# A change to a kernel

A Trainium2 kernel in raw Bass. Each change is traced through the code before it is run; then its result is given, and at the end why.

## The inputs

From the reference program:

~~~python
D_MODEL = 1024
BATCH = 1
SEQ = 128
DEPTH = 2
DEC_BATCH = 1
DEC_SEQ = 512
PAST_LEN = 128
GRID_W = 64
HEAD_DIM = 64
H_NA = 6
H_DN = 4
H_DF = 6
W_NA = H_NA * HEAD_DIM
W_DN = H_DN * HEAD_DIM
W_DF = H_DF * HEAD_DIM
DF_QK = HEAD_DIM // 2
WIN_R = 8
WIN_C = 16
QCB = 16
KCB = 32
CONV_K = 5
CHUNK = 64
Q_BLOCK = 128
D_FF = 2816
N_EXPERTS = 8
TOP_K = 2
MOE_FF = 1408
N_DENSE = (DEPTH + 1) // 2
N_MOE = DEPTH // 2
ALPHA = (2 * DEPTH) ** 0.25
BETA_INIT = (8 * DEPTH) ** -0.25
LN_EPS = 1e-5
RMS_EPS = 1e-6
ROPE_BASE = 10000.0
NEG_INF = -1e30
PROJ_SIZES = (W_NA, W_NA, W_NA, 3 * W_DN, W_DN, 2 * H_DN, 2 * H_DN, W_DF, W_DF, W_DF)
P_IN = 3 * W_NA + 4 * W_DN + 4 * H_DN + 3 * W_DF
kernel_name = 'hybrid_natten_deltanet_diffattn_step'
~~~

The reference program's inputs, by name, type and shape:

~~~text
x_prompt: float32 [1, 128, 1024]
x_sample: float32 [1, 512, 1024]
cache_na_k: float32 [1, 2, 128, 6, 64]
cache_na_v: float32 [1, 2, 128, 6, 64]
cache_df_k: float32 [1, 2, 128, 6, 64]
cache_df_v: float32 [1, 2, 128, 6, 64]
state_dn: float32 [1, 2, 2, 4, 64, 64]
c: float32 [1, 1024]
c_ctx: float32 [1024]
ada_w: float32 [2, 1024, 6144]
ada_b: float32 [2, 6144]
w_in: float32 [2, 1024, 3344]
conv_dn: float32 [2, 5, 768]
a_log_dn: float32 [2, 2, 4]
dt_bias_dn: float32 [2, 2, 4]
onorm_dn: float32 [2, 64]
rpb_na: float32 [2, 6, 15, 31]
lambda_df: float32 [2, 4, 32]
subln_df: float32 [2, 64]
w_out: float32 [2, 1024, 1024]
ln1_g: float32 [2, 1024]
ln1_b: float32 [2, 1024]
ln2_g: float32 [2, 1024]
ln2_b: float32 [2, 1024]
ffn_w_gate: float32 [1, 1024, 2816]
ffn_w_up: float32 [1, 1024, 2816]
ffn_w_down: float32 [1, 2816, 1024]
router_w: float32 [1, 1024, 8]
router_b: float32 [1, 8]
moe_w_gate: float32 [1, 8, 1024, 1408]
moe_w_up: float32 [1, 8, 1024, 1408]
moe_w_down: float32 [1, 8, 1408, 1024]
~~~

## The kernel

This version passes the check below. Parts that the changes do not touch are left out, as marked.

~~~python
import math
from contextlib import ExitStack
import numpy as np
import concourse.bass as bass
from concourse import mybir
ALU = mybir.AluOpType
ACT = mybir.ActivationFunctionType
F32 = mybir.dt.float32
U32 = mybir.dt.uint32
F32R = mybir.dt.float32r
AX = mybir.AxisListType
P = 128
D = 1024
KD = D // P
TILES = 5
TOK = TILES * P
HALF = TOK // 2
DEPTH = 2
HD = 64
H_NA, H_DN, H_DF = 6, 4, 6
W_NA, W_DN, W_DF = H_NA * HD, H_DN * HD, H_DF * HD
DFQ = HD // 2
GRID_W, ROWS = 64, 8
# ... lines 24 to 29 left out
ITEMS = (TOP_K * TOK - EXPERTS) // P + EXPERTS
# ... lines 31 to 34 left out
M_SLOTS, M_HI = 8, 4
# ... lines 36 to 40 left out
BANK = 512
# ... lines 42 to 45 left out
FEAT_TILES = 18
# ... lines 47 to 49 left out
FIRST_FEAT = ADA_FIRST
FIRST_TOKM = FIRST_FEAT + FEAT_LOADS
SECOND_ADA = FIRST_TOKM + TOKM_LOADS
FIRST_OUT = SECOND_ADA + ADA_LOADS - ADA_FIRST
LOADS = FIRST_OUT + OUT_LOADS
RING = 4
RING_W = 2 * KD * P
# ... lines 57 to 77 left out
PR_CONV = PR_RB + EXPERTS
PR_SC = PR_CONV + 6 * CONV_K
PR_RW = PR_SC + 4
PR_WAB = PR_RW + KD * EXPERTS
PR_ALL = PR_WAB + KD * 16
VT_W = 1040
NA_J = 14
HALF_R2 = 27216
# ... lines 86 to 91 stand in the diff
    c[:, C_ID:C_ID + P] = i == j
    c[:, C_UP:C_UP + P] = i <= j
    c[:, C_LO:C_LO + P] = i >= j
    c[:, C_ONE:C_ONE + P] = 1
    c[:, C_BLK:C_BLK + P] = (i // HD) == (j // HD)
    for m in range(NLEV):
        s = 1 << m
        low = (i // (2 * s) == j // (2 * s)) & (i // s % 2 == 1) & (j // s % 2 == 0)
        for d, mask in enumerate((low, low.T)):
# ... lines 101 to 111 left out
    pos = np.stack([t // GRID_W, t % GRID_W]).astype(np.float32)
    ang = pos[f // (2 * half)] * inv[f % half][:, None]
# ... lines 114 to 137 left out
def build(nc, x_in, cond_in, ada_bias_in, const_in, par_in, ln_in, ada_in, feat_in, tokm_in, out_in,
          unit_in, down_in, moe_gu_in, moe_down_in, zero_in, ctx_na_k, ctx_na_v, ctx_df_k, ctx_df_v, state_in, table_in,
          y_prompt, y_sample, new_na_k, new_na_v, new_df_k, new_df_v, new_state):
    with ExitStack() as ctx:
        arena = ctx.enter_context(nc.sbuf_tensor("arena", [P, KEPT], F32))
# ... lines 143 to 162 left out
        def bank(b, lo=0, hi=BANK):
            return psum[:, b * BANK + lo:b * BANK + hi]
# ... lines 165 to 180 left out
        slot = [ring[:, s * RING_W:(s + 1) * RING_W] for s in range(RING)]
        HTO = twin("input", KD * TOK)
        HT = HTO.rearrange("p (k t) -> p k t", k=KD)
        O = HTO.rearrange("p (t d) -> p t d", t=TILES)
        R12 = twin("stage", FEAT_TILES * TOK + TILES * VT_W + 11700)
        R1 = R12[:, 0:FEAT_TILES * TOK + TILES * VT_W]
        FT = R1[:, 0:FEAT_TILES * TOK].rearrange("p (i t) -> p i t", i=FEAT_TILES)
# ... lines 188 to 193 stand in the diff
        ACC = acc_r.rearrange("p (t d) -> p t d", t=TILES)
        HT_HI = hth_r.rearrange("p (k t) -> p k t", k=KD)
        st_y = hid_lo[:, 0:12 * TILES]
        def hi_at(p, n):
            at = RING_W + RING_W // 2 if p == UNIT_LOADS - 1 else p % 2 * RING_W
            return hi_r[:, at:at + n]
        def words(p):
# ... lines 201 to 220 left out
        kout, rot, sq_b, rs_b, rope_c, sq, rs = parts(early, 2 * W_NA, 2 * 512, TOK, TOK, P + 1024, TOK, TOK)
        squares, norms = (sq, sq_b), (rs, rs_b)
        conv_y = RL[:, 0:2 * TOK]
# ... lines 224 to 229 left out
        TT, bP, bPT, win_mask, sqo, msf, msg = parts(
            R2, H_NA * NA_J * GRID_W, SLOTS * TOK, 2 * TOK, GRID_W, (H_DN + H_DF) * HD, *[TILES * (H_DN + H_DF)] * 2)
        tab = TT.rearrange("p (h j k) -> p h j k", h=H_NA, j=NA_J)
        prob = [bP[:, s * TOK:(s + 1) * TOK] for s in range(SLOTS)]
        probT = [bPT[:, s * TOK:(s + 1) * TOK] for s in range(2)]
        (z, zr, za, sp, gg, beta, eg, tl, cd, egb) = parts(misc, *[TILES * 8] * 10)
# ... lines 236 to 243 left out
        M_HIGH = [m_hi[:, i * RING_W:(i + 1) * RING_W] for i in range(M_HI)]
        M_SLOT = slot + [m_more[:, i * RING_W:(i + 1) * RING_W] for i in range(M_SLOTS - RING)]
# ... lines 246 to 252 left out
        lgT = bPT[0:EXPERTS, 640:640 + TOK]
# ... lines 254 to 265 left out
        s_ln = sem("ln_in")
# ... lines 267 to 271 left out
        s_ctx_na = sem("ctx_na_in")
        s_ctx_df = sem("ctx_df_in")
        s_kv_out = sem("kv_out")
        s_st_out = sem("state_out")
# ... lines 276 to 282 left out
        s_ss = sem("square_sums")
# ... lines 284 to 286 left out
        s_score = sem("scores")
        s_pt = sem("probs_turned")
        s_pv = sem("values_mixed")
# ... lines 290 to 349 left out
        v_link = sem("vec_link")
# ... lines 351 to 363 left out
        v_st = [sem(f"vec_state{d}") for d in range(2)]
# ... lines 365 to 407 left out
        def mixed_before(l, more=0):
            return TILES * l + 1 + more
        def added(U, t=0):
            return ADDS * U + t + ADDED
        def hidden(U, f=0):
            return UF * U + f + 1
        ADA_BLOCKS = [(0, ADA_FIRST)] + [(i, i + ADA_UNIT) for i in range(ADA_FIRST, ADA_LOADS, ADA_UNIT)]
        def s_ada_rows(i):
# ... lines 416 to 424 stand in the diff
        MOVED, CHOSEN, GAPS, PLACED, NAMED, WEIGHED = 1, 2, 3, 4, 5, 6
        def m_load(i, p):
            return ITEM_LOADS * i + p
        def m_words(p):
            return 2 * D if p < ITEM_LOADS - 1 else D
        def m_landed(q):
            return s_ml[q % M_SLOTS], 16 * (q // M_SLOTS + 1)
# ... lines 432 to 443 left out
        for n, (a, b) in enumerate(dn_units[1:], 1):
# ... lines 445 to 447 left out
        first_item, n_items = [], 0
        for t, kind, h in jobs:
            first_item.append(n_items)
            n_items += 1 if kind == "na" else 2
        def query_scale(i):
            return HD ** -0.5 if i < 3 else DFQ ** -0.5 if 12 <= i < 15 else 1.0
        def job_of(it):
# ... lines 455 to 463 stand in the diff
        DN_G = 6
        STATE_LEVEL = 3
        def dn_pe(step, m):
            n = {"lead": 3 * m - 1 if m > 1 else 3, "turn": 3 * m + 3, "follow": 3 * m + 1}[step]
            return n + (m > STATE_LEVEL or (step == "turn" and m == STATE_LEVEL))
        block = ctx.enter_context(nc.Block())
        @block.sync
        def _(sp):
# ... lines 472 to 477 left out
            for l in range(DEPTH):
# ... lines 479 to 499 left out
                sp.dma_start(new_na_k[l], kout[:, 0:W_NA]).then_inc(s_kv_out, 16)
                sp.dma_start(new_df_k[l], kout[:, W_NA:2 * W_NA]).then_inc(s_kv_out, 16)
                sp.dma_start(new_na_v[l], VT[:, 0, 0:W_NA]).then_inc(s_kv_out, 16)
                sp.dma_start(new_df_v[l], VT[:, 0, W_NA:2 * W_NA]).then_inc(s_kv_out, 16)
                for i in range(ADA_FIRST + RING - 1, ADA_LOADS):
                    load(ada_in[l, i], SECOND_ADA + i - ADA_FIRST)
                for i in range(OUT_LOADS - 1):
                    load(out_in[l, i], FIRST_OUT + i)
                for d in range(2):
                    sp.wait_ge(v_st[d], UNITS_DN * l + 1)
                for d in range(2):
                    for h in range(H_DN):
                        r = (h % 2) * HD
                        sp.dma_start(new_state[l, d, h], states[0][r:r + HD, d, h // 2, r:r + HD]).then_inc(s_st_out, 16)
# ... lines 514 to 528 stand in the diff
                if l == 1:
                    sp.wait_ge(s_o, 20 * (l + 1))
                    for p in range(0, M_SLOTS, 2):
                        sp.dma_start(M_SLOT[p], moe_gu_in[0, p]).then_inc(s_ml[p], 16)
                sp.wait_ge(v_x1, TILES * (l + 1))
                sp.dma_start(RL[:, 2 * D:4 * D], ln_in[l, 1]).then_inc(s_ln, 16)
                if l == 1:
                    sp.dma_start(m_const, const_in[:, C_MOE:C_ALL]).then_inc(s_mc, 16)
# ... lines 537 to 580 left out
        def _(pe):
            pe.wait_ge(s_const, 32)
            pe.matmul(bank(7, 0, 8), ident, ident[:, 0:8], start=True, stop=True).then_inc(ring_used, CREDIT)
            for l in range(DEPTH):
                def rows_of(i, banks):
# ... lines 586 to 590 left out
                    for k in range(KD):
                        at = 32 * (k % 4)
                        mm = pe.matmul(bank(banks[i % 2], 0, 256)[at:at + 32],
                                       scond[:, 32 * k:32 * k + 32], w[:, k, :],
                                       start=(k < 4), stop=(k >= 4), tile_position=(0, at))
# ... lines 596 to 603 left out
                def conditioning(lo, hi, banks):
                    for i in range(lo, hi):
# ... lines 606 to 608 left out
                    columns_of(hi - 1, banks)
# ... lines 610 to 623 left out
                for i in range(FEAT_TILES):
# ... lines 625 to 632 left out
                    hi, lo = (r32(w).rearrange("p (i k f) -> p i k f", i=2, k=KD) for w in (proj_hi[n % 2], slot[fixed_slot(FIRST_FEAT + n)]))
                    for k in range(KD):
                        if i == 0:
                            pe.wait_ge(v_htl, 16 * l + k + 1)
                        for m, (w, x) in enumerate(((hi, HT_HI), (hi, HT), (lo, HT_HI))):
                            for g in range(2):
                                mm = pe.matmul(bank(b + g, 0, HALF), w[:, i % 2, k, :], r32(x[:, k, g * HALF:(g + 1) * HALF]),
# ... lines 640 to 644 left out
                for n in range(25):
# ... lines 646 to 655 left out
                    hi, lo = (r32(w).rearrange("p (k f) -> p k f", k=KD) for w in both)
                    for k in range(KD):
                        for m, (x, w) in enumerate(((HT_HI, hi), (HT_HI, lo), (HT, hi))):
# ... lines 659 to 665 left out
                for j, i in enumerate((3, 4, 5, 15, 16, 17)):
                    mm = pe.transpose(bank(6 + j // 4, (j % 4) * P, (j % 4 + 1) * P), FT[:, i, 0:P], ident)
# ... lines 668 to 670 left out
                for r in range(6):
                    pe.matmul(bank(r), perm, FT[:, 12 + r, P:TOK], start=True, stop=True).then_inc(s_rot, 1)
                pe.wait_ge(a_kout, l + 1)
                pe.wait_ge(v_kout, l + 1)
                for j in range(4):
# ... lines 676 to 678 left out
                    for g in range(2):
                        mm = pe.matmul(bank(2 * j + g, 0, HALF), blocks, squares[j % 2][:, g * HALF:(g + 1) * HALF], start=True, stop=True)
                    mm.then_inc(s_ss, 1)
                for t in range(TILES):
                    pe.wait_ge(v_norm, 4 * l + (4 if t > 3 else 4))
                    pe.wait_ge(a_silu, 6 * l + 6)
                    for j in range(4):
                        mm = pe.transpose(bank(t, j * P, (j + 1) * P), FT[:, 8 + j, t * P:(t + 1) * P], ident)
# ... lines 687 to 696 left out
                for n, tiles in enumerate(dn_units):
                    vb, ab, gb = (c * (UNITS_DN * l + n) for c in (DN_V, DN_A, DN_G))
                    for d in range(2):
                        t, b = tiles[d], 4 * d
                        cols = slice(t * P, (t + 1) * P)
                        if n:
                            pe.wait_ge(v_dn[d], vb)
                            pe.wait_ge(v_st[d], UNITS_DN * l + n)
                        for r in (0, 1):
                            rows = slice(r * HD, (r + 1) * HD)
                            for q in range(2):
                                pe.matmul(bank(b + r, q * P, (q + 1) * P), FT[rows, 8 + q, cols],
                                          FT[rows, 8 + q, cols], start=True, stop=True)
                            for q in range(2):
                                pe.matmul(bank(b + r, (2 + q) * P, (3 + q) * P), FT[rows, 8 + q, cols],
                                          FT[rows, 6 + q, cols], start=True, stop=True)
# ... lines 713 to 717 left out
                    if n < UNITS_DN - 1:
# ... lines 719 to 727 left out
                    for m in range(1, NLEV):
# ... lines 729 to 750 left out
                        if m == STATE_LEVEL:
                            if n < UNITS_DN - 1:
# ... lines 753 to 758 left out
                            for d in range(2):
                                cols = slice(tiles[d] * P, (tiles[d] + 1) * P)
                                for q in range(2):
                                    pe.matmul(bank(4 * d + 3, q * P, (q + 1) * P), FT[:, 8 + q, cols], S[:, d, q, :], start=True, stop=True)
                                for q in range(2):
                                    mm = pe.matmul(bank(4 * d + 3, (2 + q) * P, (3 + q) * P), FT[:, 6 + q, cols], S[:, d, q, :],
# ... lines 765 to 782 left out
                for d in range(2):
                    pe.wait_ge(v_dn[d], DN_V * UNITS_DN * (l + 1))
                    pe.wait_ge(v_st[d], UNITS_DN * (l + 1))
                def scores(j):
                    t, kind, h = jobs[j]
                    for i in range(1 if kind == "na" else 2):
                        it = first_item[j] + i
                        b = 2 * (it % 3)
                        if it >= 3:
                            pe.wait_ge(a_exp, n_items * l + it - 2)
                        if kind == "na":
                            rows, qi, ki = slice((h % 2) * HD, (h % 2 + 1) * HD), h // 2, 3 + h // 2
                        else:
                            r = ((h % 2) * 2 + i) * DFQ
                            rows, qi, ki = slice(r, r + DFQ), 12 + h // 2, 15 + h // 2
                        q = FT[rows, qi, t * P:(t + 1) * P]
                        pos = (r, 0) if kind == "df" else ((h % 2) * HD, 0)
                        if t == 0:
                            mm = pe.matmul(bank(b, 0, P), q, FT[rows, ki, 0:P], start=True, stop=True, tile_position=pos)
                        elif kind == "na":
                            pe.wait_ge(s_ctx_na, 32 * (l + 1))
# ... lines 804 to 819 stand in the diff
                    pr = prob[first_item[j] % SLOTS]
                    if kind == "na":
                        pe.wait_ge(a_exp, n_items * l + first_item[j] + 1)
                    else:
                        pe.wait_ge(v_p, JOBS * l + j + 1)
                    if j >= 1:
                        pe.wait_ge(a_pt, JOBS * l + j)
                    for s in range(1 if t == 0 else TILES):
                        if s == 4:
                            pe.wait_ge(v_o, JOBS * l + j)
                        dst = bank(6, s * P, (s + 1) * P) if s < 4 else bank(7, 0, P)
                        mm = pe.transpose(dst, pr[:, s * P:(s + 1) * P], ident)
                    mm.then_inc(s_pt, 1)
                def mix_values(j):
                    t, kind, h = jobs[j]
                    v_at = (0 if kind == "na" else W_NA) + h // 2 * P
                    n = 1 if t == 0 else TILES
                    pe.wait_ge(a_pt, JOBS * l + j + 1)
                    if t:
                        pe.wait_ge(v_pt, N_FIVE * l + five_before[j + 1])
# ... lines 840 to 858 stand in the diff
                        n = 2 * t + g
                        if n >= 4:
                            pe.wait_ge(v_ot, 10 * l + n - 3)
                        for j in range(4):
                            k = 4 * g + j
                            mm = pe.transpose(bank(n % 4, j * P, (j + 1) * P), O[:, t, k * P:(k + 1) * P], ident)
                        mm.then_inc(s_ot, 1)
                def gate_rows(second):
# ... lines 867 to 877 left out
                for n in range(20):
# ... lines 879 to 883 left out
                    hi, lo = (r32(w).rearrange("p (k f) -> p k f", k=KD) for w in (proj_hi[c % 2], slot[fixed_slot(FIRST_OUT + c)]))
                    for k in range(KD):
                        for m, (x, w) in enumerate(((OT_HI, hi), (OT_HI, lo), (OT, hi))):
# ... lines 887 to 898 left out
                for u in range(DENSE_UNITS if l == 0 else 0):
                    U = units_before(l) + u
                    for f in range(UF):
# ... lines 902 to 912 left out
                        hi, lo = (r32(w).rearrange("p (i k f) -> p i k f", i=2, k=KD) for w in (hi_at(f, RING_W), slot[f % RING]))
                        for i in range(2):
                            for k in range(KD):
                                for n, (w, x) in enumerate(((hi, HT_HI), (hi, HT), (lo, HT_HI))):
                                    for g in range(2):
                                        mm = pe.matmul(bank(b + 2 * i + g, 0, HALF), w[:, i, k, :],
                                                       r32(x[:, k, g * HALF:(g + 1) * HALF]),
# ... lines 920 to 923 left out
                    for c, n_blocks in enumerate(DOWN_LOADS):
# ... lines 925 to 927 left out
                        hi, lo = (r32(w).rearrange("p (n d) -> p n d", d=BANK)
                                  for w in (hi_at(p, words(p)), slot[p % RING][:, 0:words(p)]))
                        for j in range(n_blocks):
# ... lines 931 to 935 left out
                            for n, t in enumerate((0, 1, 2, 3, 4) if g == 0 else (4, 0, 1, 2, 3)):
# ... lines 937 to 942 left out
                                for m, (x, w) in enumerate(((HID_HI, hi), (HID_HI, lo), (HID_LO, hi))):
# ... lines 944 to 950 left out
            for k in range(KD):
                for g in range(2):
                    mm = pe.matmul(bank(g, 0, HALF)[0:EXPERTS], par[:, PR_RW + EXPERTS * k:PR_RW + EXPERTS * (k + 1)],
                                   HT[:, k, g * HALF:(g + 1) * HALF], start=(k == 0), stop=(k == KD - 1))
# ... lines 955 to 993 left out
            for i in range(ITEMS):
                for f in range(UF):
# ... lines 996 to 1001 left out
                    hi, lo = (r32(w).rearrange("p (k c) -> p k c", k=KD) for w in (M_HIGH[q % M_HI], M_SLOT[q % M_SLOTS]))
                    for k in range(KD):
                        cols = slice(k * P, (k + 1) * P)
                        for m, (x, w) in enumerate(((XT_HI, hi), (XT_HI, lo), (XT_LO, hi))):
# ... lines 1006 to 1014 left out
                for c in range(DN_LOADS):
# ... lines 1016 to 1020 left out
                    hi, lo = (r32(w) for w in (M_HIGH[q % M_HI], M_SLOT[q % M_SLOTS]))
                    for j in range(m_words(p) // D):
                        f = 2 * c + j
                        pe.wait_ge(v_mhl, UF * i + f + 1)
                        for g in range(2):
                            at = slice(j * D + g * BANK, j * D + (g + 1) * BANK)
                            for m, (x, w) in enumerate(((GT_HI, hi), (GT_HI, lo), (GT_LO, hi))):
# ... lines 1028 to 1036 left out
        def _(act):
# ... lines 1038 to 1044 left out
            for l in range(DEPTH):
                def move_input(second, ks):
                    for k in ks:
                        act.wait_ge(s_tr, 16 * l + 8 * second + k + 1)
                        at = 2 * (3 * KD * second + k)
                        for c, (lo, hi, src) in enumerate(((0, P, bank(2 * (k % 4) + 1, 0, P)), (P, TOK, bank(2 * (k % 4))))):
                            act.activation(HT[:, k, lo:hi], src, ACT.Identity, bias=mod[:, at + c:at + c + 1],
# ... lines 1052 to 1085 left out
                for i in range(1, FEAT_TILES, 2):
# ... lines 1087 to 1089 left out
                    act.activation(FT[:, i, :].rearrange("p (g t) -> p g t", g=2),
                                   psum[:, b * BANK:(b + 2) * BANK].rearrange("p (g t) -> p g t", g=2)[:, :, 0:HALF],
                                   ACT.Copy, scale=query_scale(i)).then_inc(a_feat, 1)
                for n in range(1, 25, 2):
# ... lines 1094 to 1101 left out
                    act.copy(VT[:, t, c * 256:c * 256 + w], bank([0, 1, 2, 3, 6, 7][n % 6], 0, w)).then_inc(a_tokm, 1)
                    if n % 4 == 3:
                        i = n // 4
                        act.wait_ge(v_conv, 6 * l + i + 1)
                        act.activation(FT[:, 6 + i, :], conv_y[:, (i % 2) * TOK:(i % 2 + 1) * TOK], ACT.Silu).then_inc(a_silu, 1)
# ... lines 1107 to 1112 left out
                act.activation(VT[:, :, 768:1024], VT[:, :, 768:1024], ACT.Silu).then_inc(a_gsil, 1)
                def square(j):
# ... lines 1115 to 1117 left out
                    act.activation(squares[j % 2], FT[:, 6 + j, :], ACT.Square).then_inc(a_sq, 1)
                def inverse_norm(j):
# ... lines 1120 to 1123 left out
                    link(act.activation(r.rearrange("p (g t) -> p g t", g=2),
                                        psum[:, 2 * j * BANK:(2 * j + 2) * BANK].rearrange("p (g t) -> p g t", g=2)[:, :, 0:HALF],
# ... lines 1126 to 1135 left out
                ab = VT[:, :, 1024:1040]
# ... lines 1137 to 1146 left out
                for n in range(UNITS_DN):
                    pb, vb = (c * (UNITS_DN * l + n) for c in (DN_PE_N, DN_V))
# ... lines 1149 to 1152 left out
                    if n < UNITS_DN - 1:
# ... lines 1154 to 1165 left out
                def exps(j):
                    t, kind, h = jobs[j]
                    for i in range(1 if kind == "na" else 2):
                        it = first_item[j] + i
                        b, s = 2 * (it % 3), it % SLOTS
                        act.wait_ge(v_nb, n_items * l + it + 1)
                        if it >= SLOTS:
                            act.wait_ge(s_pt, JOBS * l + job_of(it - SLOTS) + 1)
                        if t == 0:
                            src, dst = bank(b, 0, P), prob[s][:, 0:P]
                        else:
                            src = psum[:, b * BANK:(b + 2) * BANK].rearrange("p (g t) -> p g t", g=2)[:, :, 0:HALF]
                            dst = prob[s].rearrange("p (g t) -> p g t", g=2)
                        act.activation(dst, src, ACT.Exp, bias=nb[:, s:s + 1], accum_out=sm[:, s:s + 1]).then_inc(a_exp, 1)
                def move_probs(j):
                    w = P if jobs[j][0] == 0 else 4 * P
                    act.wait_ge(s_pt, JOBS * l + j + 1)
                    if j >= 2:
                        act.wait_ge(s_pv, JOBS * l + j - 1)
                    act.copy(probT[j % 2][:, 0:w], bank(6, 0, w)).then_inc(a_pt, 1)
                def output_norm(t):
                    ss = ssq[:, t * (H_DN + H_DF):(t + 1) * (H_DN + H_DF)]
# ... lines 1188 to 1203 stand in the diff
                    act.copy(r32(proj_hi[c % 2]), slot[fixed_slot(FIRST_OUT + c)]).then_inc(a_oh, 1)
                act.wait_ge(s_pv, JOBS * (l + 1))
                out_high(0)
                output_norm(TILES - 1)
                for n in range(10):
                    t, g = n // 2, n % 2
                    act.wait_ge(s_ot, 10 * l + n + 1)
# ... lines 1211 to 1216 left out
                for d in range(2):
                    act.wait_ge(v_st[d], UNITS_DN * (l + 1))
# ... lines 1219 to 1233 left out
                for u in range(DENSE_UNITS if l == 0 else 0):
# ... lines 1235 to 1243 left out
                    for f in range(UF):
# ... lines 1245 to 1247 left out
                        act.activation(HID_LO[:, f, :].rearrange("p (g t) -> p g t", g=2),
                                       psum[:, b * BANK:(b + 2) * BANK].rearrange("p (g t) -> p g t", g=2)[:, :, 0:HALF],
# ... lines 1250 to 1312 left out
        def _(v):
            for i, (s, n) in enumerate(((v_x2, 1), (v_acc, ADDED), (v_hid, 1)), 1):
# ... lines 1315 to 1326 left out
            def route():
                thr, nums, first, tri = (m_const[:, a:b] for a, b in ((0, 4), (4, 13), (16, 24), (24, 88)))
# ... lines 1329 to 1331 left out
                v.tensor_copy(lgT.rearrange("p (g t) -> p g t", g=2),
                              psum[0:EXPERTS, 0:2 * BANK].rearrange("p (g t) -> p g t", g=2)[:, :, 0:HALF]).then_inc(v_route, 1)
# ... lines 1334 to 1362 left out
                link(v.tensor_tensor(m_base, m_base, first, ALU.subtract))
# ... lines 1364 to 1366 left out
                link(v.tensor_tensor(at3, at3, first.unsqueeze(1).broadcast_to([P, TILES, EXPERTS]), ALU.add))
# ... lines 1368 to 1414 left out
            for l in range(DEPTH):
                v.wait_ge(s_par, 16 * (l + 1))
                v.wait_ge(a_ada, 4 * ADA_LOADS * l + 4 * ADA_FIRST)
                def move_input(second, ks):
                    for k in ks:
                        v.wait_ge(s_tr, 16 * l + 8 * second + k + 1)
                        at = 2 * (3 * KD * second + k)
                        for c, (lo, hi, src) in enumerate(((0, P, bank(2 * (k % 4) + 1, 0, P)), (P, TOK, bank(2 * (k % 4))))):
                            v.tensor_scalar(HT[:, k, lo:hi], src, mod[:, at + 2 * KD + c:at + 2 * KD + c + 1],
# ... lines 1424 to 1440 left out
                for i in range(0, FEAT_TILES, 2):
# ... lines 1442 to 1444 left out
                    v.tensor_scalar(FT[:, i, :].rearrange("p (g t) -> p g t", g=2),
                                    psum[:, b * BANK:(b + 2) * BANK].rearrange("p (g t) -> p g t", g=2)[:, :, 0:HALF],
                                    query_scale(i), None, ALU.mult).then_inc(v_feat, 1)
                def convolve(i):
                    v.wait_ge(a_feat, 9 * (l + 1))
                    y = conv_y[:, (i % 2) * TOK:(i % 2 + 1) * TOK]
                    x = FT[:, 6 + i, :]
# ... lines 1452 to 1456 left out
                    for k in (0, 1, 3, 4):
                        sh = k - 2
                        for a, b in ((0, P), (P, TOK)):
                            lo, hi = a + max(0, -sh), b - max(0, sh)
                            ins = v.scalar_tensor_tensor(y[:, lo:hi], x[:, lo + sh:hi + sh], tap(k), y[:, lo:hi], ALU.mult, ALU.add)
# ... lines 1462 to 1465 left out
                for n in range(0, 25, 2):
# ... lines 1467 to 1474 left out
                    v.tensor_copy(VT[:, t, c * 256:c * 256 + w], bank([0, 1, 2, 3, 6, 7][n % 6], 0, w)).then_inc(v_tokm, 1)
# ... lines 1476 to 1479 left out
                for r in range(6):
                    x = FT[:, 12 + r, P:TOK]
# ... lines 1482 to 1488 left out
                ab = VT[:, :, 1024:1040]
# ... lines 1490 to 1492 left out
                for j in range(4):
                    x = FT[:, 6 + j, :]
# ... lines 1495 to 1516 left out
                for n, tiles in enumerate(dn_units):
                    pb, ab_, gb, vb = (c * (UNITS_DN * l + n) for c in (DN_PE_N, DN_A, DN_G, DN_V))
# ... lines 1519 to 1525 left out
                    for d in range(2):
                        v.wait_ge(g_dn[d], gb + 2)
                        products = psum[:, 4 * d * BANK:(4 * d + 2) * BANK].rearrange("p (r c q j) -> p c q r j", r=2, c=2, q=2)
                        for c, m in enumerate((A, AQ)):
# ... lines 1530 to 1559 left out
                    for d in range(2):
                        t = tiles[d]
                        o = O[:, t, W_NA:W_NA + W_DN]
# ... lines 1563 to 1565 left out
                        if n:
                            v.wait_ge(v_dn[1 - d], DN_V * (UNITS_DN * l + n))
# ... lines 1568 to 1582 left out
                        ins.then_inc(v_st[d], 1)
# ... lines 1584 to 1595 left out
                def maxima(j):
                    t, kind, h = jobs[j]
                    for i in range(1 if kind == "na" else 2):
                        it = first_item[j] + i
                        b, s = 2 * (it % 3), it % SLOTS
                        v.wait_ge(s_score, n_items * l + it + 1)
                        if it >= SLOTS:
                            v.wait_ge(a_exp, n_items * l + it - SLOTS + 1)
                        src = psum[:, b * BANK:(b + 2) * BANK].rearrange("p (g t) -> p g t", g=2)[:, :, 0:HALF] if t else bank(b, 0, P)
                        v.tensor_reduce(nb[:, s:s + 1], src, AX.XY if t else AX.X, ALU.max, negate=True).then_inc(v_nb, 1)
                def combine(j):
                    t, kind, h = jobs[j]
                    it = first_item[j]
                    s0, s1 = it % SLOTS, (it + 1) % SLOTS
                    w = P if t == 0 else TOK
                    c = j % 4
                    if kind == "na":
                        v.wait_ge(a_exp, n_items * l + it + 1)
                        v.reciprocal(rc[:, c:c + 1], sm[:, s0:s0 + 1]).then_inc(v_p, 1)
                        return
                    v.wait_ge(a_exp, n_items * l + it + 2)
                    link(v.reciprocal(cc[:, c:c + 1], sm[:, s1:s1 + 1]))
                    link(v.scalar_tensor_tensor(cc[:, c:c + 1], cc[:, c:c + 1], sm[:, s0:s0 + 1], lam, ALU.mult, ALU.mult))
                    link(v.reciprocal(rc[:, c:c + 1], sm[:, s0:s0 + 1]))
                    v.scalar_tensor_tensor(prob[s0][:, 0:w], prob[s1][:, 0:w], cc[:, c:c + 1], prob[s0][:, 0:w],
                                           ALU.mult, ALU.add).then_inc(v_p, 1)
                def move_last(j):
                    if jobs[j][0] == 0:
                        return
                    v.wait_ge(s_pt, JOBS * l + j + 1)
                    if j >= 2:
                        v.wait_ge(s_pv, JOBS * l + j - 1)
                    v.tensor_copy(probT[j % 2][:, 4 * P:TOK], bank(7, 0, P)).then_inc(v_pt, 1)
                def outputs(j):
                    t, kind, h = jobs[j]
                    at = (0 if kind == "na" else W_NA + W_DN) + h * HD
                    v.wait_ge(s_pv, JOBS * l + j + 1)
                    v.wait_ge(v_p, JOBS * l + j + 1)
                    v.tensor_scalar(O[:, t, at:at + HD], bank(7, 256 + h % 2 * HD, 256 + h % 2 * HD + HD), rc[:, j % 4:j % 4 + 1], None, ALU.mult).then_inc(v_o, 1)
                nh = H_DN + H_DF
                v.wait_ge(a_gsil, l + 1)
                def square_sums(t):
                    o = O[:, t, W_NA:D]
                    v.wait_ge(v_o, JOBS * l + tile_end[t] + 1)
                    for d in range(2):
                        v.wait_ge(v_dn[d], DN_V * UNITS_DN * (l + 1))
                    link(v.tensor_tensor(sqo, o, o, ALU.mult))
                    ss, mf, mg = (x[:, t * nh:(t + 1) * nh] for x in (ssq, msf, msg))
                    link(v.tensor_reduce(ss, heads(sqo, nh), AX.X, ALU.add))
                    link(v.tensor_scalar(ss, ss, 1.0 / HD, RMS_EPS, ALU.mult, ALU.add))
                    link(v.tensor_scalar(mf, ss, 2.0 ** 62, 2.0 ** -64, ALU.is_lt, ALU.max))
                    link(v.tensor_scalar(mg, ss, 2.0 ** 62, 2.0 ** -32, ALU.is_lt, ALU.max))
                    v.tensor_tensor(ss, ss, mf, ALU.mult).then_inc(v_var, 1)
                def normalize(t):
                    v.wait_ge(a_rstd, NORMS * l + t + 1)
                    ss, mg = (x[:, t * nh:(t + 1) * nh] for x in (ssq, msg))
                    link(v.tensor_tensor(ss, ss, mg, ALU.mult))
                    o = O[:, t, W_NA:D]
                    link(v.tensor_tensor(heads(o, nh), heads(o, nh), ss.unsqueeze(2).broadcast_to([P, nh, HD]), ALU.mult))
                    od, oc = O[:, t, W_NA:W_NA + W_DN], O[:, t, W_NA + W_DN:D]
# ... lines 1656 to 1679 stand in the diff
                        n = 2 * t + g
                        block = (slice(None), slice(4 * g, 4 * g + 4), slice(t * P, (t + 1) * P))
                        v.wait_ge(a_ot, 10 * l + n + 1)
                        v.tensor_tensor(r32(OT[block]), bank(n % 4).rearrange("p (k j) -> p k j", k=4), high(OT_HI[block]),
                                        ALU.subtract).then_inc(v_ot, 1)
                normalize(TILES - 1)
                for t in range(TILES):
                    outputs_low(t)
                def layer_norms(which, done, stats, order):
                    for n, t in enumerate(order):
# ... lines 1690 to 1721 left out
                for u in range(DENSE_UNITS if l == 0 else 0):
# ... lines 1723 to 1731 left out
                    def add(g):
                        for n, t in enumerate((0, 1, 2, 3, 4) if g == 0 else (4, 0, 1, 2, 3)):
# ... lines 1734 to 1737 left out
                    for f in range(UF):
# ... lines 1739 to 1743 left out
                        v.tensor_tensor(h, h, psum[:, b * BANK:(b + 2) * BANK].rearrange("p (g t) -> p g t", g=2)[:, :, 0:HALF],
# ... lines 1745 to 1760 left out
                for n, t in enumerate((4, 0, 1, 2, 3) if l == 0 else range(TILES)):
# ... lines 1762 to 1765 left out
                for n, t in enumerate((4, 0, 1, 2, 3) if l == 0 else range(TILES)):
# ... lines 1767 to 1775 left out
        def _(pool):
# ... lines 1777 to 1808 left out
            for l in range(DEPTH):
# ... lines 1810 to 1814 left out
                for r in range(6):
# ... lines 1816 to 1819 left out
                    pool.tensor_tensor(rot[:, (r % 2) * 512:(r % 2 + 1) * 512], FT[:, i, P:TOK], cosT, ALU.mult).then_inc(g_rot, 1)
# ... lines 1821 to 1827 left out
                for n, tiles in enumerate(dn_units):
                    pb, ab, vb = (c * (UNITS_DN * l + n) for c in (DN_PE_N, DN_A, DN_V))
                    gb = DN_G * (UNITS_DN * l + n)
# ... lines 1831 to 1851 left out
                for h in range(H_NA):
# ... lines 1853 to 1869 left out
                for n, t in enumerate((4, 0, 1, 2, 3)):
                    pool.wait_ge(v_acc, added(DENSE_UNITS) - 4 + n)
                    pool.tensor_tensor(ACC[:, t, :], ACC[:, t, :], g_row[0 if t == 0 else 1], ALU.mult).then_inc(g_xg, 1)
_PROGRAM_INPUTS = ["x", "cond", "ada_bias", "const", "par", "ln", "ada", "feat", "tokm", "out", "unit", "down", "moe_gu", "moe_down", "zero", "ctx_na_k", "ctx_na_v",
                   "ctx_df_k", "ctx_df_v", "state", "table"]
_OUTS = [("y_prompt", (P, D)), ("y_sample", (4 * P, D)), ("new_na_k", (DEPTH, P, W_NA)), ("new_na_v", (DEPTH, P, W_NA)),
         ("new_df_k", (DEPTH, P, W_DF)), ("new_df_v", (DEPTH, P, W_DF)), ("new_dn_state", (DEPTH, 2, H_DN, HD, HD))]
def lay_out(x_prompt, x_sample, cache_na_k, cache_na_v, cache_df_k, cache_df_v, state_dn, c, c_ctx, ada_w, ada_b, w_in,
# ... lines 1878 to 1886 left out
    def rows(v):
# ... lines 1888 to 1895 left out
    q = 3 * W_NA
# ... lines 1897 to 1900 left out
    a["par"] = np.concatenate([
        rows(subln_df), rows(onorm_dn), rows(a_log_dn.reshape(L, 8)), rows(dt_bias_dn.reshape(L, 8)),
        rows(lambda_df.reshape(L, 4 * DFQ)), np.broadcast_to(router_b[0], (L, P, EXPERTS)),
        conv_dn.reshape(L, CONV_K, 6, P).transpose(0, 3, 2, 1).reshape(L, P, 30),
        rows(sc), rw, w_ab], -1)
    a["ln"] = np.stack([np.concatenate([rows(ln1_g), rows(ln1_b)], -1), np.concatenate([rows(ln2_g), rows(ln2_b)], -1)], 1)
# ... lines 1907 to 1910 left out
    a["feat"] = pairs(np.concatenate([w_in[:, :, 0:2 * W_NA], w_in[:, :, q:q + 3 * W_DN], w_in[:, :, df_at:df_at + 2 * W_DF]], -1))
    a["tokm"] = tiles_of(np.concatenate([w_in[:, :, 2 * W_NA:q], w_in[:, :, df_at + 2 * W_DF:], w_in[:, :, q + 3 * W_DN:ab_at]], -1), 4)
# ... lines 1913 to 1926 left out
    a["ctx_na_k"], a["ctx_df_k"] = feat_major(cache_na_k), feat_major(cache_df_k)
    a["ctx_na_v"], a["ctx_df_v"] = cache_na_v[0].reshape(L, P, W_NA), cache_df_v[0].reshape(L, P, W_DF)
# ... lines 1929 to 1935 left out
    a["table"] = rpb_na[:, :, row[:, :, None], col[:, None, :]].transpose(0, 2, 1, 3, 4).reshape(L, P, H_NA * NA_J * GRID_W)
    return {n: np.ascontiguousarray(v) for n, v in a.items()}
def kernel(**inputs):
# ... lines 1939 to 1942 left out
    args = [nc.dram_tensor(f"in_{n}", arrays[n].shape, F32, kind="ExternalInput").ap() for n in _PROGRAM_INPUTS]
    args += [nc.dram_tensor(f"out_{n}", shape, F32, kind="ExternalOutput").ap() for n, shape in _OUTS]
# ... lines 1945 to 1947 left out
    return (got[0].reshape(1, P, D), got[1].reshape(1, 4 * P, D), got[2].reshape(1, DEPTH, P, H_NA, HD),
            got[3].reshape(1, DEPTH, P, H_NA, HD), got[4].reshape(1, DEPTH, P, H_DF, HD), got[5].reshape(1, DEPTH, P, H_DF, HD),
            got[6].reshape(1, DEPTH, 2, H_DN, HD, HD))
~~~

## The check

Each version is built for the chip and then run in the instruction-level simulator with its race detector on. The run must end, and the outputs must be finite and agree with the reference within bounds. A version can fail by a data race, a semaphore race, a deadlock, NaN or inf, wrong values, a read of memory that it has not written, or a refusal by the build. The simulator fills memory that was never written with NaN and refuses most reads of bytes that still belong to an earlier tile.

## Change 1, to the kernel above

~~~diff
--- before.py
+++ after.py
@@ -86,6 +86,7 @@
 UNITS_DN = 5
 JOBS = TILES * (H_NA + H_DF)
 SLOTS = 6
+FIRST_PROMPT, FIRST_DIFF = 4, 3
 def constants():
     c = np.zeros((P, C_ALL), np.float32)
     i, j = np.arange(P)[:, None], np.arange(P)[None, :]
@@ -188,6 +189,8 @@
         VT = R1[:, FEAT_TILES * TOK:].rearrange("p (t d) -> p t d", t=TILES)
         OT = R1[:, 0:KD * TOK].rearrange("p (k t) -> p k t", k=KD)
         OT_HI = R1[:, KD * TOK:2 * KD * TOK].rearrange("p (k t) -> p k t", k=KD)
+        CTX_K = {"na": FT[:, 6:9, 0:P], "df": FT[:, 9:12, 0:P]}
+        CTX_V = {"na": FT[:, 6, P:P + W_NA], "df": FT[:, 7, P:P + W_DF]}
         R2 = R12[:, FEAT_TILES * TOK + TILES * VT_W:]
         hid_hi, hid_lo, hi_r, acc_r, hth_r = parts(R12, UF * TOK, UF * TOK, 2 * RING_W, TILES * D, KD * TOK)
         HID_HI, HID_LO = (r.rearrange("p (f t) -> p f t", f=UF) for r in (hid_hi, hid_lo))
@@ -416,9 +419,14 @@
             return 2 * i + any(i == lo for lo, hi in ADA_BLOCKS)
         def s_ada_columns(i):
             return 2 * i + 3 - any(i + 1 == hi for lo, hi in ADA_BLOCKS)
-        jobs = [(0, kind, h) for kind in ("na", "df") for h in range(6)]
+        prompt = [(0, kind, h) for kind in ("na", "df") for h in range(6)]
         near, diff = ([(t, kind, h) for t in range(1, TILES) for h in range(6)] for kind in ("na", "df"))
-        jobs += near[:1] + [j for pair in zip(near[1:], diff) for j in pair] + diff[-1:]
+        jobs = prompt[:FIRST_PROMPT]
+        for n in range(FIRST_DIFF):
+            jobs += [diff[n], prompt[FIRST_PROMPT + n]]
+        later = prompt[FIRST_PROMPT + FIRST_DIFF:]
+        for n, j in enumerate(near):
+            jobs += [j] + later[n:n + 1] + diff[FIRST_DIFF + n:FIRST_DIFF + n + 1]
         NORMS = TILES + 2
         tile_end = [max(n for n, j in enumerate(jobs) if j[0] == t) for t in range(TILES)]
         LOGITS, TURNED, COUNTED = 1, 2, 3
@@ -455,9 +463,6 @@
             return max(n for n in range(JOBS) if first_item[n] <= it)
         five_before = [sum(j[0] > 0 for j in jobs[:n]) for n in range(len(jobs) + 1)]
         N_FIVE = five_before[-1]
-        PROMPT_JOBS = H_NA + H_DF
-        LAST_PROMPT_NA, LAST_PROMPT_DF = H_NA - 1, PROMPT_JOBS - 1
-        SEGMENTS = ((0, PROMPT_JOBS), (PROMPT_JOBS, JOBS))
         DN_PE_N = 2 + 3 * (NLEV - 1) - 1 + 3
         DN_V = 4 + 2 * (NLEV - 1) + 2
         DN_A = 1 + (NLEV - 2) + 1
@@ -514,15 +519,13 @@
                 for d in range(2):
                     sp.wait_ge(v_dn[d], DN_V * UNITS_DN * l + DN_V * UNITS_DN)
                     sp.wait_ge(s_dn[d], DN_PE_N * UNITS_DN * l + DN_PE_N * UNITS_DN)
+                sp.dma_start(CTX_K["df"], ctx_df_k[l]).then_inc(s_ctx_df, 16)
+                sp.dma_start(CTX_V["df"], ctx_df_v[l]).then_inc(s_ctx_df, 16)
+                sp.dma_start(CTX_K["na"], ctx_na_k[l]).then_inc(s_ctx_na, 16)
+                sp.dma_start(CTX_V["na"], ctx_na_v[l]).then_inc(s_ctx_na, 16)
                 sp.dma_start(win_mask, const_in[:, C_BIAS:C_IOTA]).then_inc(s_bias_in, 16)
                 sp.dma_start(TT, table_in[l]).then_inc(s_bias_in, 16)
                 sp.wait_ge(s_kv_out, 64 * (l + 1))
-                for kind, k_src, v_src, first, v_at, last, s in (
-                        ("na", ctx_na_k, ctx_na_v, 3, 0, LAST_PROMPT_NA, s_ctx_na),
-                        ("df", ctx_df_k, ctx_df_v, 15, W_NA, LAST_PROMPT_DF, s_ctx_df)):
-                    sp.wait_ge(s_pv, JOBS * l + last + 1)
-                    sp.dma_start(FT[:, first:first + 3, 0:P], k_src[l]).then_inc(s, 16)
-                    sp.dma_start(VT[:, 0, v_at:v_at + W_NA], v_src[l]).then_inc(s, 16)
                 sp.wait_ge(s_st_out, 128 * (l + 1))
                 sp.dma_start(RL[:, 2 * D:4 * D], ln_in[l, 0]).then_inc(s_ln, 16)
                 load(out_in[l, OUT_LOADS - 1], LOADS - 1)
@@ -804,16 +807,16 @@
                             pe.wait_ge(g_tab, H_NA * l + h + 1)
                             j0 = 7 - 2 * (t - 1) - 1
                             near_bias = tab[:, h, j0:j0 + ROWS, :].rearrange("p r k -> p (r k)")
-                            for g in range(2):
-                                pe.matmul(bank(b + g, 0, HALF), q, FT[rows, ki, g * HALF:(g + 1) * HALF],
-                                          start=True, stop=False, tile_position=pos)
+                            pe.matmul(bank(b, 0, P), q, CTX_K["na"][rows, h // 2, :], start=True, stop=True, tile_position=pos)
+                            pe.matmul(bank(b, P, HALF), q, FT[rows, ki, P:HALF], start=True, stop=False, tile_position=pos)
+                            pe.matmul(bank(b + 1, 0, HALF), q, FT[rows, ki, HALF:TOK], start=True, stop=False, tile_position=pos)
                             pe.matmul(bank(b, P, HALF), ident, near_bias[:, 0:HALF - P], start=False, stop=True)
                             mm = pe.matmul(bank(b + 1, 0, HALF), ident, near_bias[:, HALF - P:4 * P], start=False, stop=True)
                         else:
                             pe.wait_ge(s_ctx_df, 32 * (l + 1))
-                            for g in range(2):
-                                mm = pe.matmul(bank(b + g, 0, HALF), q, FT[rows, ki, g * HALF:(g + 1) * HALF],
-                                               start=True, stop=True, tile_position=pos)
+                            pe.matmul(bank(b, 0, P), q, CTX_K["df"][rows, h // 2, :], start=True, stop=True, tile_position=pos)
+                            pe.matmul(bank(b, P, HALF), q, FT[rows, ki, P:HALF], start=True, stop=True, tile_position=pos)
+                            mm = pe.matmul(bank(b + 1, 0, HALF), q, FT[rows, ki, HALF:TOK], start=True, stop=True, tile_position=pos)
                         mm.then_inc(s_score, 1)
                 def turn_probs(j):
                     t, kind, h = jobs[j]
@@ -840,19 +843,19 @@
                     elif j:
                         pe.wait_ge(v_o, JOBS * l + j)
                     for s in range(n):
+                        values = VT[:, s, v_at:v_at + P] if s or t == 0 else CTX_V[kind][:, h // 2 * P:(h // 2 + 1) * P]
                         mm = pe.matmul(bank(7, 256, 256 + P), probT[j % 2][:, s * P:(s + 1) * P],
-                                       VT[:, s, v_at:v_at + P], start=(s == 0), stop=(s == n - 1))
+                                       values, start=(s == 0), stop=(s == n - 1))
                     mm.then_inc(s_pv, 1)
-                for lo, hi in SEGMENTS:
-                    scores(lo)
-                    scores(lo + 1)
-                    for j in range(lo, hi):
-                        if j > lo:
-                            mix_values(j - 1)
-                        turn_probs(j)
-                        if j + 2 < hi:
-                            scores(j + 2)
-                    mix_values(hi - 1)
+                scores(0)
+                scores(1)
+                for j in range(JOBS):
+                    if j:
+                        mix_values(j - 1)
+                    turn_probs(j)
+                    if j + 2 < JOBS:
+                        scores(j + 2)
+                mix_values(JOBS - 1)
                 for t in range(TILES):
                     pe.wait_ge(v_fin, TILES * l + t + 1)
                     for g in range(2):
@@ -1188,16 +1191,15 @@
                     act.wait_ge(v_var, NORMS * l + t + 1)
                     link(act.activation(ss, ss, ACT.Ln))
                     act.activation(ss, ss, ACT.Exp, scale=-0.5).then_inc(a_rstd, 1)
-                for lo, hi in SEGMENTS:
-                    exps(lo)
-                    exps(lo + 1)
-                    for j in range(lo, hi):
-                        move_probs(j)
-                        if j + 2 < hi:
-                            exps(j + 2)
-                        for t in range(TILES - 1):
-                            if j == tile_end[t] + 2:
-                                output_norm(t)
+                exps(0)
+                exps(1)
+                for j in range(JOBS):
+                    move_probs(j)
+                    if j + 2 < JOBS:
+                        exps(j + 2)
+                    for t in range(TILES - 1):
+                        if j == tile_end[t] + 2:
+                            output_norm(t)
                 def out_high(c):
                     act.wait_ge(*fixed_landed(l, FIRST_OUT + c))
                     act.wait_ge(ring_used, place(l, FIRST_OUT + c) - 1 + CREDIT)
@@ -1656,24 +1658,23 @@
                     link(v.tensor_tensor(heads(od, H_DN), heads(od, H_DN), par[:, PR_ON:PR_ON + HD].unsqueeze(1).broadcast_to([P, H_DN, HD]), ALU.mult))
                     link(v.tensor_tensor(od, od, VT[:, t, 768:1024], ALU.mult))
                     v.tensor_tensor(heads(oc, H_DF), heads(oc, H_DF), subw.unsqueeze(1).broadcast_to([P, H_DF, HD]), ALU.mult).then_inc(v_fin, 1)
-                for lo, hi in SEGMENTS:
-                    maxima(lo)
-                    maxima(lo + 1)
-                    combine(lo)
-                    for j in range(lo, hi):
-                        if j > lo:
-                            outputs(j - 1)
-                        for t in range(TILES - 1):
-                            if j == tile_end[t] + 2:
-                                square_sums(t)
-                            if j == tile_end[t] + 4:
-                                normalize(t)
-                        move_last(j)
-                        if j + 1 < hi:
-                            combine(j + 1)
-                        if j + 2 < hi:
-                            maxima(j + 2)
-                    outputs(hi - 1)
+                maxima(0)
+                maxima(1)
+                combine(0)
+                for j in range(JOBS):
+                    if j:
+                        outputs(j - 1)
+                    for t in range(TILES - 1):
+                        if j == tile_end[t] + 2:
+                            square_sums(t)
+                        if j == tile_end[t] + 4:
+                            normalize(t)
+                    move_last(j)
+                    if j + 1 < JOBS:
+                        combine(j + 1)
+                    if j + 2 < JOBS:
+                        maxima(j + 2)
+                outputs(JOBS - 1)
                 square_sums(TILES - 1)
                 def outputs_low(t):
                     for g in range(2):
~~~

### Trace

1. Hunks in order.
 - Constants `FIRST_PROMPT, FIRST_DIFF = 4, 3`.
 - `CTX_K`, `CTX_V`: views of FT tiles 6 to 11.
 - `jobs`: new order, prompt jobs mixed with sample jobs.
 - `PROMPT_JOBS`, `LAST_PROMPT_*`, `SEGMENTS` removed.
 - sync: four context DMAs move ahead of the bias DMAs; two `s_pv` waits removed.
 - PE scores: columns 0:P read `CTX_K`, so bank b takes two q matmuls.
 - `mix_values`: s = 0 of a sample tile reads `CTX_V`.
 - PE, act and vector: two segments become one loop over JOBS.

2. Names. `FT`, `P`, `W_NA`, `W_DF` exist before the new views. The printed uses of `SEGMENTS` and `LAST_PROMPT_*` are all replaced. Unseen lines could use them, but no printed line shows it.

3. Extents. A row of FT has 640 words. K takes columns 0:128 of tiles 6 to 8 (na) and 9 to 11 (df). V takes columns 128:512 of tile 6 (na) and tile 7 (df). Are these four disjoint? Yes. The destinations have the old shapes, [P,3,128] and [P,384], so each DMA matches its source.

4. Who still uses FT 6 to 11 when the DMAs land? Convolution, Silu, squares, normalization and the transposes of `FT[:, 8 + j, ...]` all precede the delta-net loop. That loop reads tiles 6 to 9 on PE. SP waits for `v_dn[d]` and `s_dn[d]` at their full counts before the four DMAs. Matmuls complete in program order, so the final `s_dn` also covers the earlier transposes. Silu writes reach PE through `a_silu`. The printed attention code reads tiles 0 to 5 and 12 to 17 besides the new views. Some delta-net vector and pool lines are left out. On the printed evidence the full counts order the overwrite.

5. Does anyone overwrite the views early? OT and OT_HI cover FT tiles 0 to 15. Their writers wait for `s_ot` (vector through act's `a_ot`), which PE increments after `mix_values(JOBS - 1)`. Every context read is earlier on PE. Layer 1 projections are later still, and its DMAs wait for layer 1 counts.

6. Context counts: two DMAs per kind, 16 each. PE waits for `32 * (l + 1)`, the whole sum, so DMA order does not matter. V belongs to the same sum, and `scores(j)` comes before `mix_values(j)` on PE. The first sample job is index 4, a df job; it waits for `s_ctx_df`. Index 10, the first near job, waits for `s_ctx_na` and `g_tab`.

7. Job list by hand.
 - Indices 0 to 3 are prompt na 0 to 3.
 - Indices 4 to 9 are diff0, p4, diff1, p5, diff2, p6.
 - n = 0 to 4 give triples near, later, diff at 10 to 24.
 - n = 5 to 20 give pairs at 25 to 56, and n = 21 to 23 give 57 to 59.
 
 The total is 4+6+15+32+3 = 60 = JOBS, each job once. Items are 30 + 60 = 90. `N_FIVE` is 48.

8. `tile_end`: tile 0 at 10+12+1 = 23, tile 1 at 25, tile 2 at 37, tile 3 at 49, tile 4 at 59. Do norms keep tile order? `square_sums` run at j = 25, 27, 39, 51 and last; act's `output_norm` has the same order. At j = 27 vector does normalize(0), then square_sums(1). `v_var` and `a_rstd` counts t + 1 still match. `outputs(tile_end)` is at tile_end + 1, before the sums.

9. Deadlock at j = 25? Act runs move_probs(25), exps(27), output_norm(0). exps(27) needs maxima(27), which vector reaches after outputs(24), square_sums(0), move_last(25) and combine(26). outputs(24) needs mix_values(24), which PE issues before turn_probs(25). combine(26) needs exps(26), done in act's trip 24. scores(27) on PE comes after turn_probs(25). The chain ends. The last trips, 58 and 59, issue no new scores and drain.

10. Former segment boundary: trips 11 and 12 now run `scores(j + 2)` across it. scores wait for `a_exp` at it - 2, that is items up to it - 3, the previous user of banks 2*(it % 3) and its neighbour. Prompt items use b alone. Exps of those items belong to earlier jobs, so act reaches them first.

11. Prob slots. Job 4 has items 4 and 5; job 5 item 6 in slot 0; job 6 items 7 and 8. exps for item 7 wait for the turning of job 1. Three two-item jobs in a row would need six slots, and six exist. For df, turning waits for `v_p`, so both slots of combine are read. For na, `sm` is read by combine without PE waiting; act's overwrite waits for `v_nb` of the new item, which vector issues after that combine. Vector is strict FIFO, and the maximum completes behind it.

12. Bank 7 with prompt and sample adjacent. Prompt after sample, mix_values(5): PE waits for `v_o` 5, so outputs(4) has been read. The move_last(4) read was waited for through `v_pt` in mix_values(4). Sample after prompt, turn_probs(6): s == 4 waits for `v_o` 6, so outputs(5) is done. mix_values(6) waits for `v_pt` at `five_before[7]` = 2, jobs 4 and 6. Correct. Bank 6 waits for `a_pt` j. probT[j % 2] waits for `s_pv` j - 1 on both movers, the mix of j - 2.

13. Accumulation in bank b, near job: 0:128 with start and stop; 128:320 with start; bias into 128:320 without start. The Trainium skill's PSUM page says the second start clears bits over the whole bank but not data. Columns 0:128 are already finished, and 128:320 have their bits set again before the bias adds. Bias widths are 192 and 320, as the slices say. Both q matmuls share one row tile, so no two-row-tile collision is added. Operands are SBUF fp32 on the same rows.

14. `mix_values`: prompt jobs take `VT[:, 0, ...]`, now no longer overwritten by the context loads. Sample tiles take `CTX_V[kind]` at h // 2 * 128, maximum 384. V data matches the old column meaning. Values are preserved.

15. Removed waits: `s_pv` at 6 and 12 of each layer. They protected FT 3 to 5, 15 to 17 and VT tile 0, no longer overwritten. They also delayed `RL[:, 2 * D:4 * D]` from `ln_in` and the last ring load. Does RL still hold live data? States sent out are covered by `s_st_out`, and delta-net work by `v_dn` and `s_dn`. The final `v_st` is not waited for by SP, whereas PE waited for it before any `s_pv`. If the last state write lay in RL and came after the final `v_dn`, a race would open. The placement of states and the instruction at `v_st` are left out; no printed line shows an overlap. The ring load is guarded inside `load`, whose body is also left out.

16. Weighing: the schedule, banks, slots and counts close. The riskiest new access is the context DMA into FT 6 to 11, closed by the full `v_dn` and `s_dn` waits. The residual doubt is the earlier `ln_in` write against the last state update. The forecast is a pass, with a data race as the alternative.

Verdict before the run: it passes the check (chance of passing: 75 in 100).

### Result

The version failed with a data race.

~~~text
RaceCondition: Single-core race (core 0)
WRITE(arena) without proper synchronization with prior op WRITE(arena) which is DVE instruction #386, but this WRITE is only synchronized with DVE instructions through #385. The current op is SDMA packets on HWDGE queue of SP (qSPDynamicHW) engines 0,1,2,3,4,5,6,7,8,9,10,11,12,13,14,15 (#88 on engine 0).
Prior Instruction I-26331 : DVE TensorScalarPtr out=[dt.float32@arena_set+10666:[[11460, 64], [1, 64]]] in=[dt.float32@arena_set+10666:[[11460, 64], [1, 64]], dt.float32@arena_set+6962:[[11460, 64], [1, 1]], dt.float32@psum_set+3072:[[4096, 64], [1, 64]]] op0=AluOpType.mult reverse0=False op1=AluOpType.add reverse1=False apply_transpose=False is_tensor_scalar_addr=False is_scalar_tensor_tensor=True is_tensor_tensor_scan=False negate_second_output=False  update:S[vec_link]++1
Current Instruction I-191 :  SP DMACopy wait:S[state_out]>=128 out=[dt.float32@arena_set+9386:[[11460, 128], [1, 2048]]] in=[dt.float32@in_ln_set:[[2048, 128], [1, 2048]]] queue=qSPDynamicHW mode=Copy oob_is_err=True cce_op=AluOpType.bypass single_packet=False ant_dge_precooked=True  update:S[ln_in]+=16
~~~

## Trying a fix

Step 15's residual doubt is the fault: I-191, the `ln_in` write to words 9386–11433, covers DVE #386's state block at 10666–10729. SP is ordered only through #385. Restore the lost ordering with both final `v_st` waits at this DMA, leaving the context loads early.

~~~diff
--- before.py
+++ after.py
@@ -527,4 +527,6 @@
                 sp.dma_start(TT, table_in[l]).then_inc(s_bias_in, 16)
                 sp.wait_ge(s_kv_out, 64 * (l + 1))
+                for d in range(2):
+                    sp.wait_ge(v_st[d], UNITS_DN * (l + 1))
                 sp.wait_ge(s_st_out, 128 * (l + 1))
                 sp.dma_start(RL[:, 2 * D:4 * D], ln_in[l, 0]).then_inc(s_ln, 16)
~~~

PE already waits for `v_st[d]` at `UNITS_DN * (l + 1)` before any attention score, so the count is reachable and no deadlock is added. Both directions' last state writes then precede the `ln_in` write. The four context DMAs stay ahead of these waits. What remains is a second hazard hidden behind the first, in left-out work on this part of RL or in the new job order, whose printed counts close. Chance of passing: 88 in 100.

The patched version passed the check.

The run confirms that the version passes with both final `v_st` waits before the `ln_in` DMA; it was not run on a chip. Both waits came in one patch, so neither is proven needed alone. That #386's block belongs to the states, and that a final `v_st` increment comes behind it, rests on left-out lines; the message shows #386 itself incrementing only `vec_link`. The patch cures the fault; the context loads stay early, while `ln_in` and the last `out_in` load wait.

## Why change 1 failed

The rule that decides is that a write must be ordered behind an earlier write to the same bytes. It comes from the message and from the Trainium skill's overview, which calls unsynchronised access a real hazard between independent engines. In the passing kernel SP first waited for `s_pv` at `JOBS * l + last + 1`, which PE reaches only after `pe.wait_ge(v_st[d], UNITS_DN * (l + 1))`. A chip could lose layer-norm rows too; not run.

The trace in hindsight. Step 15 found the place and the mechanism: "If the last state write lay in RL and came after the final `v_dn`, a race would open." It then closed on "no printed line shows an overlap", and step 16 forecast a pass.

The placement of the states is indeed left out, but printed lines pointed to it. `sp.wait_ge(s_st_out, 128 * (l + 1))` stands directly before the `RL` write, and 8 DMAs × 16 = 128 is exactly the read-out of `states`. Such a wait suggests that the states lie under that destination, though it could also guard a later write to them. PE also waits for the final `v_st` besides the final `v_dn`, which suggests that the latter does not stand for the former.

Step 15 also listed "delta-net work by `v_dn` and `s_dn`" as covered, which fails for the last state update. Step 10 misnumbers the trips: with the old limit `hi` = 12, `if j + 2 < hi` kept trips 10 and 11 from issuing scores, so those two now run `scores(j + 2)` across the boundary, not 11 and 12. Its wait on `a_exp` holds all the same.

To carry over. When a wait is removed, list every order it carried, directly and through the producer's own earlier waits. Test each against all later work of the waiting engine and whatever is ordered through that work, including what the change leaves alone. A wait kept just before a DMA can be a hint of which buffers share its destination.
